# A change to a kernel

A Trainium2 kernel in raw Bass. Each change is traced through the code before it is run; then its result is given, and at the end why.

## The inputs

From the reference program:

~~~python
D_MODEL = 1024
BATCH = 1
SEQ = 256
DEPTH = 2
DN_HEADS = 8
DN_DK = 128
DN_DV = 128
DN_CONV = 4
DN_CHUNK = 64
SB_HEADS = 8
SB_DH = 64
SB_BLOCK = 128
D_FF = 3584
N_EXPERTS = 8
TOP_K = 2
MOE_BLOCK = 128
EPS = 1e-6
N_DENSE = (DEPTH + 1) // 2
N_MOE = DEPTH // 2
N_BRANCH = 2
DN_QK = DN_HEADS * DN_DK
DN_V = DN_HEADS * DN_DV
SB_W = SB_HEADS * SB_DH
_WIDTHS = (2 * DN_QK + DN_V, DN_V, DN_HEADS, DN_HEADS, SB_W, SB_W, SB_W, N_BRANCH * D_MODEL)
IN_COLS = sum(_WIDTHS)
SPLIT_AT = tuple(int(s) for s in np.cumsum(_WIDTHS)[:-1])
DEPTH_2 = 1
N_MEM = 256
SSD_D_INNER = D_MODEL
SSD_HEAD_DIM = 64
SSD_HEADS = SSD_D_INNER // SSD_HEAD_DIM
SSD_GROUPS = 4
SSD_HEADS_PER_GROUP = SSD_HEADS // SSD_GROUPS
SSD_STATE = 128
SSD_CONV = 4
SSD_CHUNK = 128
SSD_CONV_DIM = SSD_D_INNER + 2 * SSD_GROUPS * SSD_STATE
DIL_PAIRS = ((128, 1), (512, 4), (2048, 16))
DIL_HEADS_PER_GROUP = 4
DIL_HEAD_DIM = 64
DIL_HEADS = len(DIL_PAIRS) * DIL_HEADS_PER_GROUP
MEM_HEADS = 4
OFF_Z = 0
def setup_inputs(seed=0):
    out = dict(first_inputs(seed))
    for name, value in second_inputs(seed + 1).items():
        if name != "x":
            out[name + "_2"] = value
    return out
def setup_inputs(seed=0):
    import zlib
    import numpy as np
    out = dict(_drawn_inputs(seed))
    spreads = {}
    factors = {'dn_out_norm': 2.702,
     'router_b': 3.534,
     'dil_q_norm_w_2': 5.625,
     'dil_k_norm_w_2': 4.982,
     'mem_norm_w_2': 5.187,
     'mem_q_norm_w_2': 7.384,
     'mem_k_norm_w_2': 6.007,
     'ssd_conv_b_2': 8.0,
     'ssd_d_2': 8.0,
     'ssd_norm_w_2': 5.355,
     'norm_ffn_w_2': 3.814}
    for name, (base, spread) in spreads.items():
        noise = np.random.default_rng([zlib.crc32(name.encode()), seed]).standard_normal(out[name].shape)
        drawn = base * np.exp(spread * noise) if base else spread * noise
        out[name] = __import__('jax').numpy.asarray(drawn.astype(out[name].dtype))
    for name, factor in factors.items():
        out[name] = (out[name] * factor).astype(out[name].dtype)
    return out
~~~

## The kernel

This version passes the check below. Parts that the changes do not touch are left out, as marked.

~~~python
from contextlib import ExitStack
import numpy as np
import concourse.bass as bass
from concourse import mybir
F32 = mybir.dt.float32
U32 = mybir.dt.uint32
I32 = mybir.dt.int32
ALU = mybir.AluOpType
ACT = mybir.ActivationFunctionType
AX = mybir.AxisListType
P = 128
T = 256
TT = T // P
D = 1024
KC = D // P
EPS = 1e-6
NEG = -1.0e30
R = 3
SLOT = 4096
NSIG = 24
L = 2
# ... lines 22 to 43 left out
NK = 128
TOPK = 16
def constants():
# ... lines 47 to 49 left out
    cols = {
# ... lines 51 to 104 left out
class Kern:
    def __init__(self, nc, ctx, a):
        self.nc, self.ctx, self.a = nc, ctx, a
        self.banks = [[ctx.enter_context(nc.semaphore(f"stage{p}_signal{i}")) for i in range(NSIG)] for p in range(2)]
        self.stage_no = 0
        self.loaded = [ctx.enter_context(nc.semaphore(f"weights_loaded{s}")) for s in range(R)]
        self.used = ctx.enter_context(nc.semaphore("weights_used"))
# ... lines 112 to 114 left out
        self.ps = ctx.enter_context(nc.psum_tensor("psum_all", [P, 8, 512], F32))
        self.issued = 0
    def sb(self, name, shape, dt=F32, ctx=None):
        return (ctx or self.ctx).enter_context(self.nc.sbuf_tensor(name, shape, dt))
    def add_group(self, name, n, loads, each=1):
        g0 = len(self.value)
# ... lines 121 to 125 left out
    def load_value(self, g, it=0, each=1):
        return self.value[g] + it * (16 * each)
    def issue(self, sp, upto):
        upto = min(upto, len(self.value))
        for name, g0, n, loads, each in self.groups:
# ... lines 131 to 133 left out
            def one(q, it, g0=g0, loads=loads):
                g = g0 + q
                wait = it * R + (g - R + 1)
                if not isinstance(wait, int) or wait > 0:
                    sp.wait_ge(self.used, wait)
                for dst, src in loads(q, it, self.ring[:, g % R]):
                    sp.dma_start(dst, src).then_inc(self.loaded[g % R], 16)
# ... lines 141 to 155 left out
    def stage(self, name):
        return Stage(self, name)
class Stage:
    def __init__(self, k, name):
        self.k, self.name = k, name
    def __enter__(self):
        k = self.k
        self.ctx = ExitStack()
        self.sems = iter(k.banks[k.stage_no % 2])
        self.block = self.ctx.enter_context(k.nc.Block())
# ... lines 166 to 169 left out
    def signals(self, n):
        return [next(self.sems) for _ in range(n)]
    def clear_last(self, pool):
        for s in self.cleared:
            pool.sem_clear(s)
    def __exit__(self, *e):
        return self.ctx.__exit__(*e)
def over_rounds(eng, n, body):
# ... lines 178 to 183 left out
        for it in range(full):
# ... lines 185 to 190 left out
def linear(k, group, n, h, dest, blk0, each=1, ahead=R):
    g0 = k.start[group]
    with k.stage(group) as st:
        block = st.block
        psum_free, copied = st.signals(2)
        @block.gpsimd
        def _(pool):
            st.clear_last(pool)
        @block.sync
        def _(sp):
            k.issue(sp, g0 + n + ahead)
        @block.tensor
        def _(pe):
            def panel(q, it):
                s = (g0 + q) % R
                pe.wait_ge(k.loaded[s], k.load_value(g0 + q, it, each))
                pe.wait_ge(psum_free, it * R + (q + 1))
                w = k.ring[:, s].rearrange("p (c n) -> p c n", c=KC)
# ... lines 209 to 212 left out
                mm.then_inc(k.used, 1)
            over_rounds(pe, n, panel)
        @block.scalar
        def _(act):
            act.sem_inc(psum_free, R)
            def panel(q, it):
                s = (g0 + q) % R
                act.wait_ge(k.used, it * R + (g0 + q + 1))
                src = k.ps[:, 2 * s:2 * s + 2, :].rearrange("p b (j t) -> p (b j) t", j=2)
                act.activation(dest[:, bass.ds(it * (4 * R) + (blk0 + 4 * q), 4)], src, ACT.Copy).then_inc(psum_free, 1)
            over_rounds(act, n, panel)
# ... lines 224 to 227 left out
def place_rows(ps, rows, p0=0):
    return ps[p0:p0 + rows, :, :].rearrange("p b (j t) -> p (b j) t", j=2)
PARAMS = [
    (0, 0, 48, "ada_b0", "ada_b", 0), (0, 48, 8, "norm_mix0", "norm_mix", 0), (0, 56, 8, "norm_ffn0", "norm_ffn", 0),
    (0, 64, 1, "out_norm0", "dn_out_norm", 0), (0, 65, 8, "c", "c", 0), (0, 73, 8, "final_norm", "final_norm", None),
    (1, 0, 48, "ada_b1", "ada_b", 1), (1, 48, 8, "norm_mix1", "norm_mix", 1), (1, 56, 8, "norm_ffn1", "norm_ffn", 1),
# ... lines 234 to 240 left out
def prologue(k):
    a = k.a
    with ExitStack() as ctx:
# ... lines 244 to 246 left out
        with k.stage("prologue") as st:
            block = st.block
            in_tables, in_rows, in_x, rows_zero, turned, moved, exp_a = st.signals(7)
            n_rows = [0]
            @block.gpsimd
            def _(pool):
                pool.memset(rows[:], 0.0).then_inc(rows_zero, 1)
            @block.sync
            def _(sp):
                sp.dma_start(k.tables[:], a["table_main"]).then_inc(in_tables, 16)
                sp.dma_start(xrow[:], a["x"][0].rearrange("(i p) d -> p i d", p=P)).then_inc(in_x, 16)
                k.issue(sp, R)
# ... lines 259 to 262 left out
                for tile, r0, n, name, src, layer in PARAMS:
                    v = a[src] if layer is None else a[src][layer]
                    v = v.rearrange("j (b p) -> (j b) p", p=P) if len(v.shape) == 2 else v.rearrange("(b p) -> b p", p=P)
                    load(rows[r0:r0 + n, tile, :], v)
                    k.col_at[name] = (tile, r0)
# ... lines 268 to 270 left out
                for r, src in ((82, "mem_q_norm_w_2"), (85, "mem_k_norm_w_2")):
                    for i, (c0, w0, n) in enumerate(((0, 0, 128), (0, 128, 64), (64, 0, 64), (0, 64, 128))):
                        row = r + (0, 1, 1, 2)[i]
                        load(rows[row:row + 1, 4, c0:c0 + n], a[src][:, w0:w0 + n])
                load(skip[:], a["ssd_d_2"].to_broadcast([P, SSH]))
                k.col_at.update(dil_q=(4, 80), dil_k=(4, 81), mem_q=(4, 82), mem_k=(4, 85), ssd_d=(4, 88))
                for l in range(L):
# ... lines 278 to 282 left out
                load(k.wdt[:], a["w_in_2"][0].rearrange("(c p) n -> p c n", p=P)[:, :, DT0:DT0 + 16])
                load(k.wrt[:], a["router_w"][0].rearrange("(c p) n -> p c n", p=P))
                load(k.rb[:], a["router_b"])
                sp.wait_ge(in_rows, n_rows[0])
            @block.tensor
            def _(pe):
                pe.wait_ge(in_tables, 16)
                pe.wait_ge(in_x, 16)
                for c in range(KC):
                    for i in range(TT):
                        mm = pe.transpose(half(k.ps, c)[:, i * P:(i + 1) * P], xrow[:, i, c * P:(c + 1) * P], k.ident)
                mm.then_inc(turned, 1)
                pe.wait_ge(in_rows, n_rows[0])
                for i in range(NPT):
                    mm = pe.transpose(k.ps[:, 4 + i // 4, (i % 4) * P:(i % 4 + 1) * P], rows[:, i, :], k.ident)
                mm.then_inc(turned, 1)
            @block.scalar
            def _(act):
                act.wait_ge(turned, 1)
                act.activation(k.xT[:], place_rows(k.ps, P)[:, 0:KC], ACT.Copy).then_inc(moved, 1)
                act.wait_ge(turned, 2)
                act.activation(k.cols[:, 0:4], k.ps[:, 4, :].rearrange("p (i r) -> p i r", i=4), ACT.Copy).then_inc(moved, 1)
                act.activation(k.cols[:, 4:5], k.ps[:, 5:6, 0:P], ACT.Copy).then_inc(moved, 1)
                act.wait_ge(moved, 3)
                act.activation(k.c_act[:], k.col("c", 0, 8), ACT.Silu).then_inc(moved, 1)
                act.wait_ge(in_rows, n_rows[0])
                for e in range(2):
                    act.activation(k.cols[64 * e:64 * e + 64, 4, 88:96],
                                   skip[64 * e:64 * e + 64].rearrange("p (b e) -> p e b", e=2)[:, e], ACT.Copy).then_inc(moved, 1)
                for n, i in ((DNH, 0), (DNH, 2), (SSH, 4)):
                    act.activation(k.nega[0:n, i:i + 1], k.hp[0:n, i:i + 1], ACT.Exp).then_inc(exp_a, 1)
            @block.vector
            def _(dve):
                dve.wait_ge(exp_a, 3)
                for n, i in ((DNH, 0), (DNH, 2), (SSH, 4)):
                    ins = dve.tensor_scalar(k.nega[0:n, i:i + 1], k.nega[0:n, i:i + 1], -1.0, None, ALU.mult)
                ins.then_inc(moved, 1)
# ... lines 320 to 363 stand in the diff
        rs = k.sb(f"rs_{name}", [P, T], ctx=ctx)
        with k.stage(name) as st:
            block = st.block
            squared, summed, mean, root, chain, done = st.signals(6)
            @block.gpsimd
            def _(pool):
                st.clear_last(pool)
            @block.scalar
            def _(act):
                for c in range(0, KC, 2):
                    act.activation(sq[:, c:c + 2], src[:, c:c + 2], ACT.Square).then_inc(squared, 1)
                act.wait_ge(mean, 1)
                act.activation(rs[:], rs[:], ACT.Sqrt).then_inc(root, 1)
            @block.tensor
            def _(pe):
                for c in range(KC):
                    pe.wait_ge(squared, c // 2 + 1)
                    mm = pe.matmul(half(k.ps, 0), k.ones, sq[:, c], start=(c == 0), stop=(c == KC - 1))
                mm.then_inc(summed, 1)
            @block.vector
            def _(dve):
                link = Chain(dve, chain)
                dve.wait_ge(summed, 1)
                dve.tensor_scalar(rs[:], half(k.ps, 0), 1.0 / D, EPS, ALU.mult, ALU.add).then_inc(mean, 1)
                dve.wait_ge(root, 1)
                link(dve.reciprocal(rs[:], rs[:]))
                link(dve.tensor_tensor(out[:], src[:], row_bc(rs[:], KC), ALU.mult))
                for c in range(KC):
                    if shift is None:
                        dve.tensor_scalar(out[:, c], out[:, c], scale[:, c:c + 1], None, ALU.mult).then_inc(done, 1)
                    else:
                        dve.tensor_scalar(out[:, c], out[:, c], scale[:, c:c + 1], shift[:, c:c + 1],
                                          ALU.mult, ALU.add).then_inc(done, 1)
def head_gates(k, name, w, n, ia, cols_g, rows_g, cols_b=None, rows_b=None, whole=False, out_b=None, keep=None):
    with ExitStack() as ctx:
        z = k.sb(f"z_{name}", [SSH, T], ctx=ctx)
        sp_ = k.sb(f"softplus_{name}", [SSH, T], ctx=ctx)
# ... lines 401 to 403 left out
        with k.stage(name) as st:
            block = st.block
            projected, biased, act_chain, logged, dve_chain, sums, turned, turned_out, spread, moved, has_beta = st.signals(11)
# ... lines 407 to 411 left out
            def _(pool):
                st.clear_last(pool)
            @block.tensor
            def _(pe):
# ... lines 416 to 422 left out
                for m, (tile, _, _) in enumerate(made):
                    for i in range(TT):
                        mm = pe.transpose(k.ps[:, 2, (2 * m + i) * n:(2 * m + i + 1) * n], tile[0:n, i * P:(i + 1) * P], k.ident[0:n, 0:n])
# ... lines 426 to 428 left out
                for m, (tile, _) in enumerate(rowed):
                    for hh in range(0, n, 4):
                        if done >= 2:
                            pe.wait_ge(moved, done - 1)
                        for e in range(4):
                            mm = pe.matmul(half(k.ps, 8 + 4 * (done % 2) + e), k.ident[0:n, hh + e:hh + e + 1].to_broadcast([n, P]),
# ... lines 435 to 438 left out
            def _(dve):
# ... lines 440 to 442 left out
                dve.tensor_scalar(z[0:n], half(k.ps, 0)[0:n], k.hp[0:n, ia + 1:ia + 2], None, ALU.add).then_inc(biased, 1)
                dve.wait_ge(logged, 1)
                link(dve.scalar_tensor_tensor(sp_[0:n], z[0:n], 0.0, sp_[0:n], ALU.max, ALU.add))
                link(dve.tensor_scalar(z[0:n], sp_[0:n], k.nega[0:n, ia:ia + 1], None, ALU.mult))
                if whole:
                    dve.tensor_tensor_scan(g[0:n], one[0:n], z[0:n], 0.0, ALU.mult, ALU.add).then_inc(sums, 1)
                else:
                    for i in range(TT):
                        ts = slice(i * P, (i + 1) * P)
                        ins = dve.tensor_tensor_scan(g[0:n, ts], one[0:n, ts], z[0:n, ts], 0.0, ALU.mult, ALU.add)
                    ins.then_inc(sums, 1)
                dve.wait_ge(turned, 1)
                for m, (_, cols, _) in enumerate(made):
                    dve.tensor_copy(cols[:], k.ps[:, 2, 2 * m * n:(2 * m + 2) * n].rearrange("p (i h) -> p i h", i=TT)).then_inc(turned_out, 1)
            @block.scalar
            def _(act):
# ... lines 459 to 467 left out
                for m, (_, rows) in enumerate(rowed):
                    for hh in range(0, n, 4):
                        act.wait_ge(spread, done + 1)
                        act.activation(rows[:, hh:hh + 4], place_rows(k.ps, P)[:, 8 + 4 * (done % 2):12 + 4 * (done % 2)], ACT.Copy).then_inc(moved, 1)
                        done += 1
def conv_silu(k, name, blk0, n, conv, bias=None):
    with ExitStack() as ctx:
        tmp = k.sb(f"tmp_{name}", [P, 2, T], ctx=ctx)
        with k.stage(name) as st:
            block = st.block
            tmp_free, step, tmp_ready = st.signals(3)
            tile, r0 = k.col_at[conv]
            @block.gpsimd
            def _(pool):
                st.clear_last(pool)
            @block.vector
            def _(dve):
                with dve.Fori(0, n // 2) as it:
                    for q in range(2):
                        x = k.proj[:, bass.ds(it * 2 + (blk0 + q), 1)]
                        y = tmp[:, q:q + 1]
                        def tap(j, q=q, it=it):
                            return k.cols[:, tile, bass.ds(it * 2 + (r0 + j * n + q), 1)]
                        dve.wait_ge(tmp_free, it * 2 + (q + 1))
                        dve.tensor_scalar(y, x, tap(3), None, ALU.mult).then_inc(step, 1)
                        for s in range(1, 4):
                            dve.wait_ge(step, it * 6 + (3 * q + s))
                            dve.scalar_tensor_tensor(y[:, :, s:T], x[:, :, 0:T - s], tap(3 - s), y[:, :, s:T],
                                                     ALU.mult, ALU.add).then_inc(step if s < 3 else tmp_ready, 1)
            @block.scalar
            def _(act):
                act.sem_inc(tmp_free, 2)
                with act.Fori(0, n // 2) as it:
                    for q in range(2):
                        act.wait_ge(tmp_ready, it * 2 + (q + 1))
                        b = 0.0 if bias is None else k.cols[:, k.col_at[bias][0], bass.ds(it * 2 + (k.col_at[bias][1] + q), 1)]
                        act.activation(k.proj[:, bass.ds(it * 2 + (blk0 + q), 1)], tmp[:, q:q + 1], ACT.Silu, bias=b).then_inc(tmp_free, 1)
def unit_rows(k, name, specs, ones):
    with ExitStack() as ctx:
        sq = k.sb(f"sq_{name}", [P, 8, T], ctx=ctx)
        with k.stage(name) as st:
            block = st.block
            squared, summed, mean, root, chain, done = st.signals(6)
            @block.gpsimd
            def _(pool):
                st.clear_last(pool)
            @block.scalar
            def _(act):
                for i, (b0, n, factor, eps, w) in enumerate(specs):
                    if i:
                        act.wait_ge(done, i)
                    act.activation(sq[:, 0:n], k.proj[:, b0:b0 + n], ACT.Square).then_inc(squared, 1)
                    act.wait_ge(mean, i + 1)
                    act.activation(sq[:, 0:n], sq[:, 0:n], ACT.Sqrt).then_inc(root, 1)
            @block.tensor
            def _(pe):
                for i, (b0, n, factor, eps, w) in enumerate(specs):
                    pe.wait_ge(squared, i + 1)
                    for c in range(0, n, 2):
                        mm = pe.matmul(k.ps[:, c // 2, :], ones, sq[:, c:c + 2], start=True, stop=True)
                    mm.then_inc(summed, 1)
            @block.vector
            def _(dve):
                link = Chain(dve, chain)
                for i, (b0, n, factor, eps, w) in enumerate(specs):
                    dve.wait_ge(summed, i + 1)
                    dve.tensor_scalar(sq[:, 0:n], place_rows(k.ps, P)[:, 0:n], factor, eps, ALU.mult, ALU.add).then_inc(mean, 1)
# ... lines 535 to 541 left out
def delta_rule(k, l):
    H = DNH
    SYS = [(c, hh) for c in range(TT) for hh in (0, 4)]
    with ExitStack() as ctx:
# ... lines 546 to 561 left out
        with k.stage(f"delta_products{l}") as st:
# ... lines 563 to 565 left out
            def _(pool):
                st.clear_last(pool)
            @block.sync
            def _(sp):
                sp.dma_start(level[:], k.a["table_level"].rearrange("p (n t) -> p n t", n=7)).then_inc(in_level, 16)
                sp.wait_ge(in_level, 16)
# ... lines 572 to 587 left out
            def _(dve):
# ... lines 589 to 592 left out
                for g, (c, hh) in enumerate(SYS):
                    for e in range(4):
                        dve.scalar_tensor_tensor(decay[:, g, e], grow[:, hh + e, c * P:(c + 1) * P], gcol[:, c, hh + e:hh + e + 1],
                                                 k.neg_le, ALU.subtract, ALU.add).then_inc(spread, 1)
# ... lines 597 to 615 left out
            def _(act):
                act.wait_ge(facs, 1)
                for c in range(2):
                    act.activation(fac[:, c], fac[:, c], ACT.Exp).then_inc(facs_e, 1)
                for g in range(4):
                    act.wait_ge(spread, 4 * g + 4)
                    act.activation(decay[:, g], decay[:, g], ACT.Exp).then_inc(decayed, 1)
                act.activation(grow[:, :, P:T], grow[:, :, P:T], ACT.Exp).then_inc(ends, 1)
        mt = k.proj[:, V0:V0 + 8].rearrange("p b (j t) -> p (b j) t", j=2).rearrange("p (g e) t -> p g e t", g=4)
        px = k.proj[:, K0:K0 + 8].rearrange("p b (j t) -> p (b j) t", j=2).rearrange("p (g e) t -> p g e t", g=4)
        with k.stage(f"delta_inverse{l}") as st:
# ... lines 627 to 631 left out
            def _(pool):
                st.clear_last(pool)
            @block.vector
            def _(dve):
                for g in range(4):
                    for x in (xi, xt):
                        dve.tensor_copy(x[:, g], row_bc(k.ident, 4)).then_inc(started, 1)
# ... lines 639 to 685 left out
            def _(act):
                for n in range(28):
                    act.wait_ge(right, n + 1)
                    if n >= 4:
                        act.wait_ge(both, n - 4 + 1)
                    act.activation(px[:, n % 4], bank(n % 2), ACT.Copy).then_inc(copied, 1)
# ... lines 692 to 694 left out
        with k.stage(f"delta_outputs{l}") as st:
# ... lines 696 to 700 left out
            def _(pool):
                st.clear_last(pool)
# ... lines 703 to 725 left out
            def _(act):
                act.wait_ge(first, 1)
                act.activation(v0[:, 0], banks(0), ACT.Copy).then_inc(first_out, 1)
                act.wait_ge(first, 2)
                act.activation(nw, banks(2), ACT.Copy, scale=-1.0).then_inc(first_out, 1)
                act.wait_ge(second, 1)
                act.activation(s1, banks(4), ACT.Copy).then_inc(second_out, 1)
                act.wait_ge(third, 1)
                act.activation(v0[:, 1], banks(0), ACT.Copy).then_inc(third_out, 1)
                act.wait_ge(second, 2)
                act.activation(o4[:, :, :, 0:P], banks(6), ACT.Copy).then_inc(second_out, 1)
                act.wait_ge(fourth, 1)
                act.activation(o4[:, :, :, P:T], banks(2), ACT.Copy).then_inc(third_out, 1)
    with ExitStack() as ctx:
        sq = k.sb(f"sq_out{l}", [P, 8, T], ctx=ctx)
        with k.stage(f"delta_norm{l}") as st:
# ... lines 742 to 745 left out
            def _(pool):
                st.clear_last(pool)
            @block.scalar
            def _(act):
                act.activation(sq[:], k.o[:, 0:8], ACT.Square).then_inc(squared, 1)
                act.activation(z, z, ACT.Silu).then_inc(squared, 1)
                act.wait_ge(mean, 1)
                act.activation(sq[:], sq[:], ACT.Sqrt).then_inc(root, 1)
            @block.tensor
            def _(pe):
                pe.wait_ge(squared, 1)
                for c in range(4):
                    mm = pe.matmul(k.ps[:, c, :], k.ones, sq[:, 2 * c:2 * c + 2], start=True, stop=True)
                mm.then_inc(summed, 1)
            @block.vector
            def _(dve):
                link = Chain(dve, chain)
                dve.wait_ge(summed, 1)
                dve.tensor_scalar(sq[:], place_rows(k.ps, P)[:, 0:8], 1.0 / P, EPS, ALU.mult, ALU.add).then_inc(mean, 1)
# ... lines 765 to 770 left out
def to_tokens(k, name, blk0, n, out):
    with k.stage(name) as st:
        turned, moved = st.signals(2)
        block = st.block
        @block.gpsimd
        def _(pool):
            st.clear_last(pool)
        @block.tensor
        def _(pe):
            for b in range(n):
                for i in range(TT):
                    mm = pe.transpose(place_rows(k.ps, P)[:, b, i * P:(i + 1) * P], k.proj[:, blk0 + b, i * P:(i + 1) * P], k.ident)
                mm.then_inc(turned, 1)
        @block.scalar
        def _(act):
            act.wait_ge(turned, n)
            for i in range(TT):
                act.activation(out[:, i].rearrange("p (b d) -> p b d", b=n), place_rows(k.ps, P)[:, 0:n, i * P:(i + 1) * P], ACT.Copy).then_inc(moved, 1)
def stick_breaking(k, l):
    W = T + P
    with ExitStack() as ctx:
# ... lines 792 to 796 left out
        with k.stage(f"sb_heads{l}") as st:
            block = st.block
            scored, z_ready, act_chain, logged, dve_chain, summed_in, summed, shifted, attn, out_ready, out_taken = st.signals(11)
            H = SBH
# ... lines 801 to 803 left out
            def _(pool):
                st.clear_last(pool)
            @block.tensor
            def _(pe):
# ... lines 808 to 822 left out
                def mix(h):
# ... lines 824 to 826 left out
                    r0 = 64 * (h % 2)
# ... lines 828 to 838 left out
            def _(dve):
# ... lines 840 to 848 left out
                def third(h):
# ... lines 850 to 852 left out
                    dve.tensor_tensor(diag(zz), diag(zz), row_bc(k.neg_lt, 2), ALU.add).then_inc(shifted, 1)
# ... lines 854 to 861 left out
            def _(act):
# ... lines 863 to 876 left out
                def take(b):
                    act.wait_ge(out_ready, 2 * b + 2)
                    act.activation(k.o[:, 8 + b], k.ps[:, 4 + b % 2, 0:T], ACT.Copy).then_inc(out_taken, 1)
# ... lines 880 to 886 left out
def branches(k, name, parts, gates, wout, gate):
    n_all = sum(len(p) for p, _ in parts) + 2
    first = parts[0][0][0][0]
    with ExitStack() as ctx:
        merged = k.sb(f"merged_{name}", [P, KC, T], ctx=ctx)
        tmp = k.sb(f"tmp_{name}", [P, KC, T], ctx=ctx)
        with k.stage(name) as st:
# ... lines 894 to 896 left out
            def _(pool):
                st.clear_last(pool)
            @block.sync
            def _(sp):
                k.issue(sp, first + n_all + R)
# ... lines 902 to 904 left out
            def _(act):
                for i in range(len(parts)):
                    act.activation(gate_of(i), gate_of(i), ACT.Sigmoid).then_inc(opened, 1)
# ... lines 908 to 910 left out
            def _(pe):
                for i, (panels, src0) in enumerate(parts):
# ... lines 913 to 915 left out
                    if wide:
                        total = sum(p[1] for p in panels)
                        if total > 4 or len(panels) > 1:
                            for g, kb in panels:
                                pe.wait_ge(k.loaded[g % R], k.value[g])
                        else:
                            pe.wait_ge(k.loaded[panels[0][0] % R], k.value[panels[0][0]])
# ... lines 923 to 930 left out
                        mm.then_inc(k.used, len(panels))
                    else:
                        for m, (g, _) in enumerate(panels):
                            pe.wait_ge(k.loaded[g % R], k.value[g])
# ... lines 935 to 939 left out
                            mm.then_inc(k.used, 1)
                pe.wait_ge(taken, len(parts))
                for m in range(2):
                    g = wout + m
                    pe.wait_ge(k.loaded[g % R], k.value[g])
# ... lines 945 to 949 left out
                    mm.then_inc(k.used, 1)
            @block.vector
            def _(dve):
                link = Chain(dve, chain)
                n_used = first
                for i, (panels, _) in enumerate(parts):
                    n_used += len(panels)
                    dve.wait_ge(k.used, n_used)
# ... lines 958 to 961 left out
                    else:
                        dve.wait_ge(taken, i)
                        link(dve.tensor_tensor(tmp[:], ps, gate_of(i), ALU.mult))
                        dve.tensor_tensor(merged[:], merged[:], tmp[:], ALU.add).then_inc(taken, 1)
                for j in range(KC):
                    dve.wait_ge(k.used, n_used + 1 + j // 4)
# ... lines 968 to 972 left out
def swiglu(k, group, experts, gate, weight=None):
    g0 = k.start[group]
    F = FF // 512
    with ExitStack() as ctx:
# ... lines 977 to 979 left out
        with k.stage(group) as st:
# ... lines 981 to 984 left out
            def _(pool):
                st.clear_last(pool)
                pool.memset(zero[:], 0.0).then_inc(zeroed, 1)
# ... lines 988 to 996 left out
            def _(sp):
# ... lines 998 to 1003 left out
                def rnd(e, f):
                    for q in range(R):
                        slot = k.ring[:, (g0 + q) % R]
                        sp.wait_ge(k.used, (e * F + f) * R + (g0 + q - R + 1))
# ... lines 1008 to 1013 left out
                        sp.dma_start(dst, src).then_inc(k.loaded[(g0 + q) % R], 16)
# ... lines 1015 to 1022 left out
            def _(pe):
# ... lines 1024 to 1026 left out
                def rnd(e, f):
                    it = e * F + f
                    for q in range(2):
                        pe.wait_ge(k.loaded[(g0 + q) % R], k.load_value(g0 + q, it))
# ... lines 1031 to 1037 left out
                    pe.wait_ge(k.loaded[(g0 + 2) % R], k.load_value(g0 + 2, it))
                    w2 = k.ring[:, (g0 + 2) % R].rearrange("p (b n) -> p b n", b=4)
                    for j in range(4):
# ... lines 1041 to 1044 left out
                        if j == 0:
                            mm.then_inc(k.used, 2)
                        if j == 3:
                            mm.then_inc(k.used, 1)
# ... lines 1049 to 1062 left out
            def _(dve):
                def rnd(e, f):
                    it = e * F + f
                    for j in range(4):
                        dve.wait_ge(silued, it * 4 + (j + 1))
                        dve.wait_ge(k.used, it * R + g0)
                        if weight is None:
                            dve.tensor_tensor(act_t[:, j:j + 1], s[:, j:j + 1], half(k.ps, 2 * j + 1).unsqueeze(1), ALU.mult).then_inc(hidden, 1)
                        else:
                            dve.tensor_tensor(s[:, j:j + 1], s[:, j:j + 1], half(k.ps, 2 * j + 1).unsqueeze(1), ALU.mult).then_inc(weighed, 1)
                            dve.wait_ge(weighed, it * 4 + (j + 1))
                            dve.tensor_tensor(act_t[:, j:j + 1], s[:, j:j + 1], weight[:, bass.ds(e, 1)], ALU.mult).then_inc(hidden, 1)
                over(dve, rnd)
                dve.wait_ge(out_done, 1)
                for j in range(KC):
                    dve.scalar_tensor_tensor(k.xT[:, j], acc[j], gate[:, j:j + 1], k.xT[:, j], ALU.mult, ALU.add).then_inc(chain, 1)
def router(k, weight):
    with ExitStack() as ctx:
# ... lines 1081 to 1088 left out
        with k.stage("router") as st:
# ... lines 1090 to 1092 left out
            def _(pool):
                st.clear_last(pool)
# ... lines 1095 to 1111 left out
            def _(dve):
# ... lines 1113 to 1127 left out
                dve.tensor_tensor(wt[:], wt[:], w2[:], ALU.add).then_inc(weighed, 1)
            @block.scalar
            def _(act):
                act.wait_ge(apart, 1)
                act.activation(pr[:, :, 1], pr[:, :, 1], ACT.Exp).then_inc(exped, 1)
                act.wait_ge(turned, 1)
                act.activation(wr[:], k.ps[0:NE, 2, 0:T], ACT.Copy).then_inc(turned_out, 1)
                act.wait_ge(spread, 1)
                act.activation(weight[:], place_rows(k.ps, P)[:, 8:16], ACT.Copy).then_inc(moved, 1)
def memory_keys(k, mk, mv):
    with ExitStack() as ctx:
        mt = k.sb("memT", [P, KC, T], ctx=ctx)
        with ExitStack() as c2:
            rows = k.sb("mem_rows", [P, TT, D], ctx=c2)
            with k.stage("memory_load") as st:
# ... lines 1143 to 1145 left out
                def _(pool):
                    st.clear_last(pool)
                @block.sync
                def _(sp):
                    sp.dma_start(rows[:], k.a["mem_2"][0].rearrange("(i p) d -> p i d", p=P)).then_inc(in_mem, 16)
                @block.tensor
                def _(pe):
                    pe.wait_ge(in_mem, 16)
                    for c in range(KC):
                        for i in range(TT):
                            mm = pe.transpose(half(k.ps, c)[:, i * P:(i + 1) * P], rows[:, i, c * P:(c + 1) * P], k.ident)
                    mm.then_inc(turned, 1)
                @block.scalar
                def _(act):
                    act.wait_ge(turned, 1)
                    act.activation(mt[:], place_rows(k.ps, P)[:, 0:KC], ACT.Copy).then_inc(moved, 1)
# ... lines 1162 to 1167 left out
        with k.stage("memory_k_move") as st:
            moved, = st.signals(1)
            @st.block.gpsimd
            def _(pool):
                st.clear_last(pool)
            @st.block.scalar
            def _(act):
                act.activation(mk[:], k.proj[:, 0:6], ACT.Copy).then_inc(moved, 1)
# ... lines 1176 to 1180 left out
        def _(pool):
            st.clear_last(pool)
        @st.block.sync
        def _(sp):
            sp.dma_start(dst, k.a[name]).then_inc(in_table, 16)
            sp.wait_ge(in_table, 16)
def memory_unit(k, name, b0, w, masks):
    with ExitStack() as ctx:
        sq = k.sb(f"sq_{name}", [P, 6, T], ctx=ctx)
        with k.stage(name) as st:
# ... lines 1191 to 1193 left out
            def _(pool):
                st.clear_last(pool)
            @block.scalar
            def _(act):
                act.activation(sq[:], k.proj[:, b0:b0 + 6], ACT.Square).then_inc(squared, 1)
                act.wait_ge(mean, 1)
                act.activation(sq[:], sq[:], ACT.Sqrt).then_inc(root, 1)
# ... lines 1201 to 1210 left out
            def _(dve):
                link = Chain(dve, chain)
                dve.wait_ge(summed, 1)
                dve.tensor_scalar(sq[:], place_rows(k.ps, P)[:, 0:6], 1.0 / MD, EPS, ALU.mult, ALU.add).then_inc(mean, 1)
# ... lines 1215 to 1219 left out
def ssd(k):
    W = T + P
    with ExitStack() as ctx:
# ... lines 1223 to 1229 left out
        with k.stage("ssd_products") as st:
# ... lines 1231 to 1233 left out
            def _(pool):
                st.clear_last(pool)
# ... lines 1236 to 1246 left out
            def _(dve):
                dve.wait_ge(turned, 1)
                for i in range(TT):
                    src = place_rows(k.ps, P)[:, 0:8, i * P:(i + 1) * P].rearrange("p b (h e) -> p b h e", h=2)
                    dt = dtcol[:, i].rearrange("p (b h) -> p b h", b=8).unsqueeze(3).to_broadcast([P, 8, 2, 64])
                    dve.tensor_tensor(xdt[:, i].rearrange("p (b h e) -> p b h e", b=8, h=2), src, dt, ALU.mult).then_inc(moved, 1)
            @block.scalar
            def _(act):
                act.wait_ge(multiplied, 1)
                act.activation(cb[:], k.ps[:, 4:8, 0:W], ACT.Copy).then_inc(moved, 1)
        dec = k.sb("ssd_decay", [P, 4, W], ctx=ctx)
        with k.stage("ssd_heads") as st:
            block = st.block
            spread, placed, exped, chain, weights, out_ready, out_taken = st.signals(7)
            H = SSH
            @block.gpsimd
            def _(pool):
                st.clear_last(pool)
            @block.tensor
            def _(pe):
                def row(h):
                    if h >= 2:
                        pe.wait_ge(placed, 3 * (h - 1))
                    pe.matmul(k.ps[:, h % 2, 0:T], k.ident[0:SSH, h:h + 1].to_broadcast([SSH, P]), g[:], start=True, stop=True).then_inc(spread, 1)
                def mix(h):
# ... lines 1272 to 1274 left out
                    r0 = 64 * (h % 2)
# ... lines 1276 to 1284 left out
            def _(dve):
                def place(h):
# ... lines 1287 to 1291 left out
                    dve.scalar_tensor_tensor(d[:, 0:P], r[:, 0:P], a0, k.neg_le, ALU.subtract, ALU.add).then_inc(placed, 1)
                    dve.tensor_scalar(d[:, P:T], r[:, P:T], a0, None, ALU.subtract).then_inc(placed, 1)
                    dve.scalar_tensor_tensor(d[:, T:W], r[:, P:T], a1, k.neg_le, ALU.subtract, ALU.add).then_inc(placed, 1)
# ... lines 1295 to 1297 left out
                def take(b):
                    dve.wait_ge(out_ready, 2 * b + 2)
                    dve.scalar_tensor_tensor(k.o[:, b], k.proj[:, XS0 + b], k.col("ssd_d", b, 1), k.ps[:, 4 + b % 2, 0:T],
                                             ALU.mult, ALU.add).then_inc(out_taken, 1)
# ... lines 1302 to 1309 left out
            def _(act):
                for h in range(H):
                    act.wait_ge(placed, 3 * h + 3)
                    act.activation(dec[:, h % 4], dec[:, h % 4], ACT.Exp).then_inc(exped, 1)
    with ExitStack() as ctx:
        sq = k.sb("ssd_sq", [P, 8, T], ctx=ctx)
        rs = k.sb("ssd_rs", [P, 4, T], ctx=ctx)
        with k.stage("ssd_norm") as st:
# ... lines 1318 to 1321 left out
            def _(pool):
                st.clear_last(pool)
            @block.scalar
            def _(act):
                act.activation(z, z, ACT.Silu).then_inc(squared, 1)
                act.wait_ge(gated, 1)
                act.activation(sq[:], k.o[:, 0:8], ACT.Square).then_inc(squared, 1)
                act.wait_ge(mean, 1)
                act.activation(rs[:], rs[:], ACT.Sqrt).then_inc(root, 1)
            @block.tensor
            def _(pe):
                pe.wait_ge(squared, 2)
                for q in range(SSG):
                    for e in range(2):
                        mm = pe.matmul(half(k.ps, q), k.ones, sq[:, 2 * q + e], start=(e == 0), stop=(e == 1))
                mm.then_inc(summed, 1)
            @block.vector
            def _(dve):
# ... lines 1340 to 1344 left out
                dve.tensor_scalar(rs[:], place_rows(k.ps, P)[:, 0:4], 1.0 / (2 * P), EPS, ALU.mult, ALU.add).then_inc(mean, 1)
# ... lines 1346 to 1369 left out
            def _(pool):
                st.clear_last(pool)
            @block.sync
            def _(sp):
                sp.dma_start(posi[:], k.a["positions_2"]).then_inc(in_pos, 16)
            @block.tensor
            def _(pe):
                for c in range(6):
                    pe.matmul(k.ps[:, c, :], k.perm, k.proj[:, DQ0 + 2 * c:DQ0 + 2 * c + 2], start=True, stop=True).then_inc(rotated, 1)
                pe.wait_ge(pos_f, 1)
                pe.matmul(k.ps[:, 7, 0:T], k.ones[0:1, :], posf[:], start=True, stop=True).then_inc(spread, 1)
# ... lines 1381 to 1405 left out
            def _(act):
                act.wait_ge(angled, 1)
                act.activation(sn[:], sn[:], ACT.Sin).then_inc(sined, 1)
                act.activation(cs[:], cs[:], ACT.Sin).then_inc(sined, 1)
def softmax_heads(k, name, n_items, width, score, scale, mask, mix, n_out, dst0):
    WM = max(width(n) for n in range(n_items))
    with ExitStack() as ctx:
        sc = k.sb(f"scores_{name}", [P, 2, WM], ctx=ctx)
# ... lines 1414 to 1421 left out
            def _(pool):
                st.clear_last(pool)
# ... lines 1424 to 1490 left out
def dilated(k):
# ... lines 1492 to 1494 left out
    with ExitStack() as ctx:
# ... lines 1496 to 1510 left out
        def mix(pe, n, pt):
            j, i = n // 2, n % 2
            r0 = 64 * (j % 2)
# ... lines 1514 to 1548 left out
def peer_choice(k, i1t, i2t, gt):
    H = PH
    with ExitStack() as ctx:
        qt = k.sb("peer_q", [P, 2 * H, T], ctx=ctx)
        linear(k, "peer_query", 4, k.h, qt, 0, ahead=2)
        sc = k.sb("peer_scores", [P, TT, 2 * H, NK], ctx=ctx)
# ... lines 1555 to 1561 left out
                def _(pool):
                    st.clear_last(pool)
                @block.sync
                def _(sp):
                    sp.dma_start(kn[:], k.a["peer_sub_keys_2"][0].rearrange("h c k d -> k (h c) d")).then_inc(in_keys, 16)
# ... lines 1567 to 1580 left out
                def _(act):
                    act.wait_ge(turned, 1)
                    act.activation(kt[:], four(0), ACT.Copy).then_inc(moved, 1)
                    for i in range(TT):
                        act.wait_ge(scored, i + 1)
                        act.activation(sc[:, i], four(4 * (1 - i)), ACT.Copy).then_inc(scores_out, 1)
# ... lines 1587 to 1601 left out
            def _(pool):
                st.clear_last(pool)
# ... lines 1604 to 1641 left out
            def _(act):
                act.wait_ge(apart, 1)
                act.activation(top[:], top[:], ACT.Exp).then_inc(exped, 1)
                act.wait_ge(turned, 1)
                for n, out in enumerate((i1t, i2t, gt)):
                    act.activation(out[:], half(k.ps, n), ACT.Copy).then_inc(moved, 1)
            @block.tensor
            def _(pe):
                pe.wait_ge(chosen, 4)
                for n, src in enumerate((key[:, 0], key[:, 1], top[:])):
                    for i in range(TT):
                        mm = pe.transpose(half(k.ps, n)[:, i * P:(i + 1) * P], src[:, i].rearrange("p h r -> p (h r)"), k.ident)
                mm.then_inc(turned, 1)
# ... lines 1655 to 1663 left out
            def _(pool):
                st.clear_last(pool)
# ... lines 1666 to 1686 left out
            def _(act):
                act.sem_inc(moved, 2)
                with act.Fori(0, T // Q) as it:
                    for b in range(2):
                        act.wait_ge(multiplied, it * 2 + b + 3)
                        act.activation(grid[:, :, bass.ds(it * Q + 4 * b, 4)], k.ps[:, b, :].rearrange("p (q j) -> p j q", q=4), ACT.Copy).then_inc(moved, 1)
def peer_experts(k, grid, dt):
    g0 = k.start["peer"]
# ... lines 1695 to 1704 left out
            def _(pool):
                st.clear_last(pool)
                pool.memset(zrow[:], 0.0).then_inc(zeroed, 1)
                pool.memset(zero, 0.0).then_inc(zeroed, 1)
            @block.sync
            def _(sp):
                k.issue(sp, g0 + NP + R)
# ... lines 1712 to 1805 left out
            def _(pool):
                st.clear_last(pool)
            @block.tensor
            def _(pe):
                for i in range(TT):
                    for c in range(KC):
                        mm = pe.transpose(k.ps[:, 2 * i + c // 4, (c % 4) * P:(c % 4 + 1) * P], k.xT[:, c, i * P:(i + 1) * P], k.ident)
                    mm.then_inc(turned, 1)
            @block.scalar
            def _(act):
                for i in range(TT):
                    act.wait_ge(turned, i + 1)
                    act.activation(rows[:, i].rearrange("p (b n) -> p b n", b=2), k.ps[:, 2 * i:2 * i + 2, :], ACT.Copy).then_inc(moved, 1)
            @block.sync
            def _(sp):
                for i in range(TT):
                    sp.wait_ge(moved, i + 1)
                    sp.dma_start(out[0, i * P:(i + 1) * P, :], rows[:, i, :]).then_inc(stored, 16)
                sp.wait_ge(stored, 16 * TT)
def setup(k):
    a = k.a
    k.ring = k.sb("weight_ring", [P, R, SLOT])
    k.xT = k.sb("residual", [P, KC, T])[:]
    k.h = k.sb("hidden_in", [P, KC, T])[:]
    k.cols = k.sb("param_cols", [P, NPT, P])
    k.col_at = {}
    k.mod = k.sb("mod", [P, L, 48])
    k.c_act = k.sb("c_act", [P, KC])
# ... lines 1834 to 1844 left out
    k.ident, k.ones, k.tri_ge, k.ones64 = table("ident"), table("ones"), table("tri_ge"), table("ones64")
    k.neg_le, k.msk_lt, k.neg_lt = table("neg_le"), table("msk_lt"), table("neg_lt")
    k.iota, k.perm, k.inv = table("iota"), table("perm"), table("inv")
    def col(name, i, n):
        tile, r0 = k.col_at[name]
        return k.cols[:, tile, r0 + i:r0 + i + n]
    k.col = col
# ... lines 1852 to 1946 left out
        turned = k.sb("down_turned", [P, KC, P], ctx=ctx)
# ... lines 1948 to 1962 left out
    main, _, level, memh, dil = constants()
    given = {n: np.ascontiguousarray(inputs[n]) for n in _INS}
    given.update(table_main=main, table_level=level, table_memh=memh, table_dil=dil)
# ... lines 1966 to 1973 left out
~~~

## The check

Each version is built for the chip and then run in the instruction-level simulator with its race detector on. The run must end, and the outputs must be finite and agree with the reference within bounds. A version can fail by a data race, a semaphore race, a deadlock, NaN or inf, wrong values, a read of memory that it has not written, or a refusal by the build. The simulator fills memory that was never written with NaN and refuses most reads of bytes that still belong to an earlier tile.

## Change 1, to the kernel above

~~~diff
--- before.py
+++ after.py
@@ -320,44 +320,59 @@
 def modulation(k):
     g0 = k.start["ada0"]
     n = 12
-    with k.stage("modulation") as st:
-        block = st.block
-        psum_free, added, scaled = st.signals(3)
-        @block.gpsimd
-        def _(pool):
-            st.clear_last(pool)
-        @block.sync
-        def _(sp):
-            k.issue(sp, g0 + 2 * n + R)
-        @block.tensor
-        def _(pe):
-            for l in range(L):
-                def panel(q, it, g=g0 + l * n, l=l):
-                    s = (g + q) % R
-                    pe.wait_ge(k.loaded[s], k.load_value(g + q, it))
-                    pe.wait_ge(psum_free, it * R + (l * n + q + 1))
-                    w = k.ring[:, s].rearrange("p (c n) -> p c n", c=KC)
-                    for j in range(4):
+    with ExitStack() as ctx:
+        row = k.sb("mod_row", [1, R, 512], ctx=ctx)
+        with k.stage("modulation") as st:
+            block = st.block
+            row_moved, turned, added, scaled = st.signals(4)
+            @block.gpsimd
+            def _(pool):
+                st.clear_last(pool)
+            @block.sync
+            def _(sp):
+                k.issue(sp, g0 + 2 * n + R)
+            @block.tensor
+            def _(pe):
+                for l in range(L):
+                    def panel(q, it, g=g0 + l * n, l=l):
+                        s = (g + q) % R
+                        pe.wait_ge(k.loaded[s], k.load_value(g + q, it))
+                        pe.wait_ge(row_moved, it * R + (l * n + q + 1))
+                        w = k.ring[:, s].rearrange("p (c n) -> p c n", c=KC)
                         for c in range(KC):
-                            mm = pe.matmul(k.ps[:, s, j:j + 1], w[:, c, j * P:(j + 1) * P], k.c_act[:, c:c + 1],
-                                           start=(c == 0), stop=(c == KC - 1))
-                    mm.then_inc(k.used, 1)
-                over_rounds(pe, n, panel)
-        @block.vector
-        def _(dve):
-            dve.sem_inc(psum_free, R)
-            for l in range(L):
-                def panel(q, it, g=g0 + l * n, l=l):
-                    dve.wait_ge(k.used, it * R + (g + q + 1))
-                    tile, r0 = k.col_at[f"ada_b{l}"]
-                    dve.tensor_tensor(k.mod[:, l, bass.ds(it * (4 * R) + 4 * q, 4)], k.ps[:, (g + q) % R, 0:4],
-                                      k.cols[:, tile, bass.ds(it * (4 * R) + (r0 + 4 * q), 4)], ALU.add).then_inc(psum_free, 1)
-                over_rounds(dve, n, panel)
-            dve.wait_ge(psum_free, 2 * n + R)
-            for l in range(L):
-                for j, w in ((1, "norm_mix"), (4, "norm_ffn")):
-                    sc = k.mod[:, l, 8 * j:8 * j + 8]
-                    dve.scalar_tensor_tensor(sc, sc, 1.0, k.col(f"{w}{l}", 0, 8), ALU.add, ALU.mult).then_inc(scaled, 1)
+                            mm = pe.matmul(k.ps[0:1, s, :], k.c_act[:, c:c + 1], w[:, c], start=(c == 0), stop=(c == KC - 1))
+                        mm.then_inc(k.used, 1)
+                        pe.wait_ge(row_moved, it * R + (l * n + q + 4))
+                        pe.wait_ge(added, it * R + (l * n + q + 1))
+                        for j in range(4):
+                            mm = pe.matmul(k.ps[:, 3 + s, j:j + 1], row[0:1, s, j * P:(j + 1) * P], k.ones[0:1, 0:1],
+                                           start=True, stop=True)
+                        mm.then_inc(turned, 1)
+                    over_rounds(pe, n, panel)
+            @block.scalar
+            def _(act):
+                act.sem_inc(row_moved, R)
+                for l in range(L):
+                    def panel(q, it, g=g0 + l * n, l=l):
+                        s = (g + q) % R
+                        act.wait_ge(k.used, it * R + (g + q + 1))
+                        act.activation(row[0:1, s, :], k.ps[0:1, s, :], ACT.Copy).then_inc(row_moved, 1)
+                    over_rounds(act, n, panel)
+            @block.vector
+            def _(dve):
+                dve.sem_inc(added, R)
+                for l in range(L):
+                    def panel(q, it, g=g0 + l * n, l=l):
+                        dve.wait_ge(turned, it * R + (l * n + q + 1))
+                        tile, r0 = k.col_at[f"ada_b{l}"]
+                        dve.tensor_tensor(k.mod[:, l, bass.ds(it * (4 * R) + 4 * q, 4)], k.ps[:, 3 + (g + q) % R, 0:4],
+                                          k.cols[:, tile, bass.ds(it * (4 * R) + (r0 + 4 * q), 4)], ALU.add).then_inc(added, 1)
+                    over_rounds(dve, n, panel)
+                dve.wait_ge(added, 2 * n + R)
+                for l in range(L):
+                    for j, w in ((1, "norm_mix"), (4, "norm_ffn")):
+                        sc = k.mod[:, l, 8 * j:8 * j + 8]
+                        dve.scalar_tensor_tensor(sc, sc, 1.0, k.col(f"{w}{l}", 0, 8), ALU.add, ALU.mult).then_inc(scaled, 1)
 def rms(k, name, src, out, scale, shift=None, upto=0):
     with ExitStack() as ctx:
         sq = k.sb(f"sq_{name}", [P, KC, T], ctx=ctx)
~~~

### Trace

1. Hunk by hunk.
- `row = k.sb("mod_row", [1, R, 512], ctx=ctx)`: a new SBUF tile, three slots of 512 fp32 on partition 0.
- Signals: `psum_free, added, scaled` become `row_moved, turned, added, scaled`.
- PE: the 32 single-column matmuls per panel become 8 matmuls into `k.ps[0:1, s, :]` (banks 0 to 2). Then come 4 matmuls from `row` into `k.ps[:, 3 + s, j:j + 1]` (banks 3 to 5).
- ACT: a new stream copies bank `s` to `row[0:1, s, :]`.
- DVE: it waits on `turned` instead of `k.used`, reads bank `3 + (g + q) % R`, and increments `added`.

2. Shapes of the first matmul. `w` is the ring slot of 4096 viewed with `c=KC`, so `w[:, c]` is [128, 512]. The stationary operand `k.c_act[:, c:c + 1]` is [128, 1]. The Trainium skill gives a matmul as `lhsT.T @ rhs`, so the output is [1, 512]: entry m is the sum over p of `c_act[p,c] * w[p,c,m]`. The old form gave the same sum for m = j*128 + partition. 512 fp32 are 2048 bytes, exactly one bank, and bank `s` holds nothing else. The c = 0 matmul starts the group and c = 7 stops it; no other start falls in bank `s` between them.

3. Shapes of the second matmul. Stationary `row[0:1, s, j*P:(j+1)*P]` is [1, 128] and moving `k.ones[0:1, 0:1]` is [1, 1], both from partition 0. The output is [128, 1], with partition m holding `row[j*128 + m]` times the table entry. Is that entry 1? `rms` sums squares with `k.ones` and only afterwards multiplies by `1.0 / D`, and the positions are spread with `k.ones[0:1, :]`, so it is 1.0. Each j has `start=True` in one bank. A start clears written-bits over the bank but leaves the data, and none of these columns accumulates, so columns 0 to j-1 survive. DVE then reads `0:4` of that bank, the orientation it read before.

4. Counts. Let p = l*12 + it*3 + q, from 0 to 23; 12 is four full rounds of 3, so the slot `(g + q) % R` does not move with `it`. ACT starts with `act.sem_inc(row_moved, R)`, so `row_moved` is 3, and it is p+4 after copy p.
- p = 0: the first PE wait is `row_moved` 1, met by 3. Eight matmuls run, `k.used` reaches g0+1, and ACT passes its wait `g + q + 1` and copies, giving 4. PE's second wait is 4 and is met; `added` 1 is met by the initial 3. `turned` becomes 1, DVE adds, and `added` becomes 4.
- p = 3 (l = 0, it = 1, q = 0): the first wait is 4, meaning copy 0 has left the bank. The `added` wait is 3+1 = 4, meaning DVE has finished panel 0 in bank 3+s.
- p = 12 (l = 1, it = 0, q = 0): `row_moved` 13, then 16; `added` 13, met once panel 9 is added. Panel 9 is the last user of that slot.
- p = 23: `row_moved` 24, then 27; `added` 24. DVE's final wait is `2 * n + R` = 27, equal to 3 + 24.

5. Can the circle PE to ACT to PE lock? PE's wait for p+4 follows the matmul that raises `k.used` for p, and ACT needs only that value. PE's `added` wait needs DVE panel p-3, which needs only `turned` p-2, already raised three panels earlier. SP refills a slot on `k.used`, raised before the new waits. No edge runs backwards.

6. Can ACT overwrite `row` slot s while PE still reads it for panel p-3? ACT writes panel p after `act.wait_ge(k.used, it * R + (g + q + 1))`. That increment rides on the last big matmul of panel p, issued on PE after the four turning matmuls of p-3. The Trainium skill says matmuls start and complete in program order, and that LDWEIGHTS alone may be pulled ahead. Pulling a load forward only makes a read of p-3 earlier, and it cannot pass its own `row_moved` wait if that wait holds the sequencer ahead of the instruction. So the increment for p comes after the reads of p-3.

7. PSUM engine pairs. ACT reads bank s only while PE is held at the `row_moved` p+4 wait, so the two do not meet there. DVE reads bank 3+s while PE may be on panels p+1 and p+2, which are in the other two slots of each trio; PE's return to this bank is held by `added`. ACT touches banks 0 to 2 and DVE banks 3 to 5, so they share none.

8. Removed waits. DVE's wait on `k.used` used to order its PSUM read after the matmuls. Now `mm.then_inc(turned, 1)` on the fourth turning matmul does so. Ring slots are read only by the first eight matmuls, and `k.used` sits on the last of those, so an SP refill cannot catch the turning step. The closing `scaled` operations on `k.mod` still follow the full count of additions, now through `added`.

9. Semaphore ownership. `row_moved` rises only from ACT, `turned` only from PE, `added` only from DVE. The initial increments and the later ones come from the same engine and all push one way; no wait below the total can be met by another engine's progress. Four signals are within `NSIG` = 24. `clear_last` stays on gpsimd; the lines that choose `cleared` are not printed.

10. Legality and space. ACT reads PSUM and writes SBUF in fp32 at partition 0, 512 elements in and out; DVE has a single PSUM input. `row` costs 3*512*4 = 6144 bytes per partition, reserved across all partitions, and is released with `ctx`. `rms` takes 8 KiB for `sq` alone, and the total cannot be formed from the printed lines. Each `row` slot is written whole by ACT before its first read, and bank columns 0:4 are all written before DVE reads.

11. Weighing. No fault was found in counts, layout or ordering. The riskiest new access is ACT's rewrite of `row[0:1, s, :]`, closed by `mm.then_inc(k.used, 1)` on a matmul that follows the old readers in PE order. What remains open is the unseen space total and the left-out part of `over_rounds`. The forecast is a pass.

Verdict before the run: it passes the check (chance of passing: 90 in 100).

### Result

The version passed the check.

## Why change 1 passed

A near version failed with a data race:

~~~text
PsumBankConflict: PSUM bank conflict (core 0): PE WRITE(psum_all) and the earlier DVE READ(psum_all) both use PSUM bank 3, partitions 0-31, and nothing orders them: the earlier instruction is DVE instruction #4 and engine PE is only synchronized with DVE instructions through #3.
Prior Instruction I-467 : DVE TensorTensor out=[dt.float32@mod_set:R[DVE_tmp_474][[96, 128], [1, 4]]] in=[dt.float32@psum_all_set+1536:[[4096, 128], [1, 4]], dt.float32@param_cols_set:R[DVE_tmp_472][[640, 128], [1, 4]]] op=AluOpType.add  update:S[stage1_signal2]++1
[cut]
~~~

From that version to this one:

~~~diff
--- before.py
+++ after.py
@@ -341,9 +341,11 @@
                         w = k.ring[:, s].rearrange("p (c n) -> p c n", c=KC)
                         for c in range(KC):
-                            mm = pe.matmul(k.ps[0:1, s], k.c_act[:, c:c + 1], w[:, c], start=(c == 0), stop=(c == KC - 1))
+                            mm = pe.matmul(k.ps[0:1, s, :], k.c_act[:, c:c + 1], w[:, c], start=(c == 0), stop=(c == KC - 1))
                         mm.then_inc(k.used, 1)
                         pe.wait_ge(row_moved, it * R + (l * n + q + 4))
+                        pe.wait_ge(added, it * R + (l * n + q + 1))
                         for j in range(4):
-                            mm = pe.transpose(k.ps[:, 3 + s, j:j + 1], row[0:1, s, j * P:(j + 1) * P], k.ident[0:1, 0:1])
+                            mm = pe.matmul(k.ps[:, 3 + s, j:j + 1], row[0:1, s, j * P:(j + 1) * P], k.ones[0:1, 0:1],
+                                           start=True, stop=True)
                         mm.then_inc(turned, 1)
                     over_rounds(pe, n, panel)
@@ -355,8 +357,9 @@
                         s = (g + q) % R
                         act.wait_ge(k.used, it * R + (g + q + 1))
-                        act.activation(row[0:1, s], k.ps[0:1, s], ACT.Copy).then_inc(row_moved, 1)
+                        act.activation(row[0:1, s, :], k.ps[0:1, s, :], ACT.Copy).then_inc(row_moved, 1)
                     over_rounds(act, n, panel)
             @block.vector
             def _(dve):
+                dve.sem_inc(added, R)
                 for l in range(L):
                     def panel(q, it, g=g0 + l * n, l=l):
@@ -366,5 +369,5 @@
                                           k.cols[:, tile, bass.ds(it * (4 * R) + (r0 + 4 * q), 4)], ALU.add).then_inc(added, 1)
                     over_rounds(dve, n, panel)
-                dve.wait_ge(added, 2 * n)
+                dve.wait_ge(added, 2 * n + R)
                 for l in range(L):
                     for j, w in ((1, "norm_mix"), (4, "norm_ffn")):
~~~

The weakest place is reuse of the turning banks. Bank `3 + s` is written by PE, read by DVE, and written again by PE three panels later. `row_moved` orders PE only after ACT, and ACT waits only on `k.used`, which PE raises; neither carries a DVE event.

The near version had no PE wait on `added`, so nothing told PE that DVE had finished. The message names that pair: a DVE add reading at offset 1536 = 3 × 512, bank 3, which increments `stage1_signal2`. That is `added`, third from `st.signals(4)`. PE was synchronized only through DVE #3. The prologue prints three DVE operations, so #4 is likely the add of panel 0 and the PE write likely belongs to panel 3.

`pe.wait_ge(added, it * R + (l * n + q + 1))` closes it, with `dve.sem_inc(added, R)` as initial credit: panel 3 waits for 4 = 3 + 1, panel 0's add. The final DVE wait moves from 24 to 27 to match. Swapping `transpose` for `matmul` gives no ordering.

The deciding rule comes from the message, and the Trainium skill's PSUM page agrees: two engines on one bank and quadrant must be ordered, and on trn2 a collision is a hardware error. Neither version's chip run is shown (not run).

The trace in hindsight. The forecast was right. Steps 4 and 7 decided it: `added` starts at 3, panel 3 needs 4, panel 12 needs 13 and panel 23 needs 24, so each write to bank `3 + s` follows the add made three panels before. Step 4's even rounds and unbroken slot order rest on left-out lines of `over_rounds`, and step 9 leaves `cleared` unseen. Step 6 leaned on an "if" about the load held by its wait; its main support, the `k.used` increment after the old readers, stands. The result settles, for the simulator, the space doubt of step 10, the unseen rounds and the value 1.0 inferred for `k.ones`; it does not settle the chip's load pull-ahead.

To carry over. When a change adds a second PSUM hop with its own rotating banks, check that the writer waits on the reader of that hop; a wait on the first hop's copier says nothing about the second reader when that reader is on another engine and no wait of the copier carries its event. Recount the initial credit and the final wait together.
